# A change to a kernel

A Trainium2 kernel in raw Bass for eight cores. Each change is traced through the code before it is run; then its result is given, and at the end why.

## The inputs

From the reference program:

~~~python
D_MODEL = 1024
BATCH = 1
SEQ = 1024
DEPTH = 2
PLE_DIM = 256
N_MIXERS = 2
HEAD_DIM = 64
N_HEADS = D_MODEL // HEAD_DIM
ATTN_WIDTH = N_HEADS * HEAD_DIM
WIN_DIL = ((128, 1), (512, 4), (2048, 16))
N_GROUPS = len(WIN_DIL)
ROPE_THETA = 10000.0
CONV_WIDTH = 31
CONV_CH = D_MODEL
RMS_EPS = 1e-6
LN_EPS = 1e-5
NEG_INF = -1e30
ATTN_IN_COLS = 3 * N_GROUPS * ATTN_WIDTH + ATTN_WIDTH
CONV_IN_COLS = 3 * CONV_CH
N_ATTN_LAYERS = (DEPTH + 1) // 2
N_CONV_LAYERS = DEPTH // 2
kernel_name = "hybrid_dilated_attn_conformer_trunk"
_drawn_inputs = setup_inputs
def setup_inputs(seed: int = 0) -> dict:
    key = jax.random.key(seed)
    ks = jax.random.split(key, 16)
    nrm = jax.random.normal
    f32 = jnp.float32
    x = nrm(ks[0], (BATCH, SEQ, D_MODEL), f32)
    p = nrm(ks[1], (DEPTH, BATCH, SEQ, PLE_DIM), f32)
    offset = jax.random.randint(ks[2], (BATCH, 1), 0, SEQ, dtype=jnp.int32)
    positions = jnp.arange(SEQ, dtype=jnp.int32)[None, :] + offset
    pre_norm_g = 1.0 + 0.05 * nrm(ks[3], (DEPTH, D_MODEL), f32)
    post_norm_g = 1.0 + 0.05 * nrm(ks[4], (DEPTH, D_MODEL), f32)
    attn_w_in = nrm(ks[5], (N_ATTN_LAYERS, D_MODEL, ATTN_IN_COLS), f32) * D_MODEL ** -0.5
    attn_w_out = nrm(ks[6], (N_ATTN_LAYERS, ATTN_WIDTH, D_MODEL), f32) * ATTN_WIDTH ** -0.5
    conv_w_in = nrm(ks[7], (N_CONV_LAYERS, D_MODEL, CONV_IN_COLS), f32) * D_MODEL ** -0.5
    conv_dw_w = nrm(ks[8], (N_CONV_LAYERS, CONV_WIDTH, CONV_CH), f32) * CONV_WIDTH ** -0.5
    conv_dw_b = 0.02 * nrm(ks[9], (N_CONV_LAYERS, CONV_CH), f32)
    conv_ln_g = 1.0 + 0.05 * nrm(ks[10], (N_CONV_LAYERS, CONV_CH), f32)
    conv_ln_b = 0.02 * nrm(ks[11], (N_CONV_LAYERS, CONV_CH), f32)
    conv_w_out = nrm(ks[12], (N_CONV_LAYERS, CONV_CH, D_MODEL), f32) * CONV_CH ** -0.5
    ple_w_proj = nrm(ks[13], (DEPTH, PLE_DIM, D_MODEL), f32) * PLE_DIM ** -0.5
    ple_w_gate = nrm(ks[14], (DEPTH, D_MODEL, D_MODEL), f32) * D_MODEL ** -0.5
    return {"x": x, "p": p, "positions": positions,
            "pre_norm_g": pre_norm_g, "post_norm_g": post_norm_g,
            "attn_w_in": attn_w_in, "attn_w_out": attn_w_out,
            "conv_w_in": conv_w_in, "conv_dw_w": conv_dw_w, "conv_dw_b": conv_dw_b,
            "conv_ln_g": conv_ln_g, "conv_ln_b": conv_ln_b, "conv_w_out": conv_w_out,
            "ple_w_proj": ple_w_proj, "ple_w_gate": ple_w_gate}
def setup_inputs(seed=0):
    import zlib
    import numpy as np
    out = dict(_drawn_inputs(seed))
    spreads = {}
    factors = {'conv_dw_b': 2.687, 'conv_ln_b': 5.144}
    for name, (base, spread) in spreads.items():
        noise = np.random.default_rng([zlib.crc32(name.encode()), seed]).standard_normal(out[name].shape)
        drawn = base * np.exp(spread * noise) if base else spread * noise
        out[name] = jnp.asarray(drawn.astype(out[name].dtype))
    for name, factor in factors.items():
        out[name] = (out[name] * factor).astype(out[name].dtype)
    return out
~~~

## The kernel

This version passes the check below. Parts that the changes do not touch are left out, as marked.

~~~python
from contextlib import ExitStack
import numpy as np
import concourse.bass as bass
from concourse import mybir
F32 = mybir.dt.float32
F32R = mybir.dt.float32r
I32 = mybir.dt.int32
ACT = mybir.ActivationFunctionType
ALU = mybir.AluOpType
AXX = mybir.AxisListType.X
NCORES = 8
P = 128
SEQ, DM = 1024, 1024
KC = DM // P
OWN = SEQ // NCORES
HALO = 32
NQ = OWN + HALO
RES = 4
NL = SEQ // RES
# ... lines 20 to 22 left out
HPAIRS = DM // (2 * HD)
# ... lines 24 to 45 left out
DEEP = NL // SUB
NPAIR = SUB // 2
NQD = NQL // SUB
NPL = NPAIR * RES
# ... lines 50 to 58 left out
K2, Q2, K1, Q1, K0, Q0, V0, V1 = range(8)
# ... lines 60 to 74 left out
NRAW, NW = 8, 3
CHUNK_LIST = [("2a", 2, K2), ("2b", 2, K2), ("Q", 2, Q2), ("1a", 1, K1), ("1b", 1, K1), ("Q", 1, Q1), ("0", 0, K0), ("Q", 0, Q0),
              ("0", 0, V0), ("1a", 1, V1), ("1b", 1, V1)]
USED = [hp * len(CHUNK_LIST) + 1 + max(c for c, chunk in enumerate(CHUNK_LIST) if chunk[2] == b) for hp in range(HPAIRS) for b in range(PER_HP)]
# ... lines 79 to 81 left out
def wait(eng, sem, value):
    if value > 0:
        eng.wait_ge(sem, value)
# ... lines 85 to 93 left out
    def sem(self, name):
        return self.ctx.enter_context(self.nc.semaphore(f"{self.prefix}_{name}"))
# ... lines 96 to 99 left out
class Weights:
    def __init__(self, m, stream, tokens):
        self.stream, self.tokens = stream, tokens
        self.raw = [m.sb(f"w_raw{i}", [P, DM]) for i in range(NRAW)]
        self.hi = [m.sb(f"w_hi{i}", [P, DM], F32R) for i in range(NW)]
        self.lo = [m.sb(f"w_lo{i}", [P, DM], F32R) for i in range(NW)]
        self.s_raw = [m.sem(f"w_raw_in{i}") for i in range(NRAW)]
# ... lines 107 to 111 left out
    def load(self, sp, i):
        before = i - NRAW
        if before in SPLIT:
            sp.wait_ge(self.s_lo, SPLIT.index(before) + 1)
        elif before in W_X:
            sp.wait_ge(self.s_px, RES * (W_X.index(before) + 1))
        elif before == W_V2[-1]:
            sp.wait_ge(self.s_o2, HPAIRS)
        elif before >= 0:
            sp.wait_ge(self.s_mm, USED[before])
        source = self.tokens[W_X.index(i)] if i in W_X else self.stream[i]
        sp.dma_start(self.raw[i % NRAW][:], source).then_inc(self.s_raw[i % NRAW], 16)
    def wait_raw(self, eng, i):
        eng.wait_ge(self.s_raw[i % NRAW], 16 * (i // NRAW + 1))
    def act_hi(self, act, n):
        if n < len(SPLIT):
            self.wait_raw(act, SPLIT[n])
            if n >= NW:
                act.wait_ge(self.s_mm, USED[SPLIT[n - NW]])
            act.activation(self.hi[n % NW][:], self.raw[SPLIT[n] % NRAW][:], ACT.Copy).then_inc(self.s_hi, 1)
    def lo_part(self, eng, n):
        if n < len(SPLIT):
            eng.wait_ge(self.s_hi, n + 1)
            eng.tensor_tensor(self.lo[n % NW][:], self.raw[SPLIT[n] % NRAW][:], f(self.hi[n % NW][:]),
                               ALU.subtract).then_inc(self.s_lo, 1)
# ... lines 137 to 139 left out
    def whole(self, i, k):
        return self.raw[i % NRAW][:, k * P:(k + 1) * P]
# ... lines 142 to 147 left out
QUERIES = (ATQ, (RES, NL), (NQL, 1))
SETS = {
    "2a": (0, (HALF, 1)),
    "2b": (HALF, (HALF, 1)),
    "1a": (AT1, (2, NL), (L1, 1)),
    "1b": (2 * NL + AT1, (2, NL), (L1, 1)),
    "0": (AT0, (RES, NL), (L0, 1)),
    "Q": QUERIES,
}
def attention(nc, a, keep):
    w, h = keep.w, keep.h
    CHUNKS = CHUNK_LIST
    SIZES = [int(np.prod([n for n, _ in SETS[s][1:]])) for s, _, _ in CHUNKS]
    KPLACE = [0, HALF, None, 0, 2 * L1, None, 0, None]
    NKQ, CV, NCH = 8, 8, len(CHUNKS)
    KEY_CHUNKS = [c for c in range(NKQ) if CHUNKS[c][0] != "Q"]
# ... lines 164 to 167 left out
    NVC, NVCOPY = 1 + RES, 3
    VCOPY = (1, 2, 2, 3, 3)
    own_sizes = [min(P, NOWN - i * P) for i in range(OWN_TILES)]
    with ExitStack() as ctx:
# ... lines 172 to 183 stand in the diff
        rcol = m.sb("rstd_of_keys", [P, NRC])
        rope = m.sb("rope_parts_or_mixed", [P, HPAIRS * 2 * NQ])
        mixed = [places[:, at_prob:at_prob + HPAIRS * 2 * NQ], rope[:, :]]
        IN_PARTS = (0, 2)
        keys, queries = {}, {}
        for g, n in enumerate((NK0, RES * L1, SEQ)):
# ... lines 190 to 199 left out
        rstd = m.sb("rstd", [P, SEQ])
        warm = m.sb("warm", [P, 1])
        v_all = m.sb("v_turned_in", [P, NK0 + 2 * NOWN])
        v_group0, v_pair = v_all[:, 0:NK0], v_all[:, NK0:].rearrange("p (r n) -> p r n", r=2)
        at_rstd = XSLOTS * SEQ + RES * P
        select = places[:, XSLOTS * SEQ:at_rstd].rearrange("p (r n) -> p r n", r=RES)
        rstd_c = places[:, at_rstd:at_rstd + NL]
# ... lines 207 to 216 stand in the diff
        halves = [slice(i * HALF, (i + 1) * HALF) for i in range(2)]
        bank_p, bank_s, bank_t, bank_o = keep.bank_p, keep.bank_s, keep.bank_t, keep.bank_o
        s_turn = m.sem("turned")
        s_consts = m.sem("constants_in")
        s_gain = m.sem("gain_in")
        s_rest = m.sem("rest_in")
        s_pos = m.sem("positions_in")
        s_x = [m.sem(f"x_in{k}") for k in range(KC)]
# ... lines 225 to 232 stand in the diff
        s_hhi = m.sem("h_hi_done")
        s_hlo = m.sem("h_lo_done")
        s_hq = m.sem("h_queries_done")
        s_chain = m.sem("rope_chain")
# ... lines 237 to 269 left out
        EXTRA = {3: bank_s[:, halves[0]], 4: bank_s[:, halves[1]], 5: bank_t[:, halves[0]], 6: bank_t[:, halves[1]], CV + 1: bank_o[:]}
        piece_banks = [bank_t[:, halves[1]], bank_o[:]]
# ... lines 272 to 277 left out
        px_banks = [(bank_p[0], bank_p[1]), (bank_p[2], bank_o)]
# ... lines 279 to 297 left out
        def turn_half(hp, what):
            n = len(TURNS) * hp + TURNS.index(what)
            before, (kind, i) = (n - 2) // len(TURNS), TURNS[(n - 2) % len(TURNS)]
            reader = (s_v, NVC * before + i + 1) if kind == "v" else (s_pT, RES * before + i + 1)
            return n % 2 * HALF, reader if n >= 2 else None
        with nc.Block() as block:
            @block.sync
            def _(sp):
# ... lines 306 to 322 stand in the diff
                for to, source in rest:
                    sp.dma_start(to, source).then_inc(s_rest, 16)
                for i in range(NRAW, W_OUT[0] + KC):
                    w.load(sp, i)
                sp.wait_ge(s_turn, NKQ * HPAIRS)
                for k in range(2):
                    sp.dma_start(keep.pw0[k][:], a.pw0[:, k, :]).then_inc(keep.s_pw0, 16)
                sp.wait_ge(w.s_mm, USED[W_ZA + HPAIRS - 1])
                sp.dma_start(keep.hq[:], a.xq).then_inc(keep.s_x, 16)
                for i in range(W_GATE[0], W_GATE[0] + KC - 2):
                    w.load(sp, i)
                sp.wait_ge(s_rest, 16 * len(rest))
            @block.tensor
            def _(pe):
                def chunk_read(i):
# ... lines 338 to 342 left out
                    else:
                        pe.wait_ge(s_vT, NVCOPY * h0 + c0 - CV + 1)
                def new_chunk(hp, c):
# ... lines 346 to 348 left out
                    if hp == 0 and c in EXTRA:
                        if c >= 6:
                            pe.wait_ge(s_read, len(PIECES) - (1 if c == 6 else 0))
# ... lines 352 to 354 left out
                def project(hp, c):
                    i = PER_HP * hp + CHUNKS[c][2]
                    out = new_chunk(hp, c)
                    if i in SPLIT:
                        n = SPLIT.index(i)
                        pe.wait_ge(w.s_lo, n + 1)
                        for k in range(KC):
                            last = three_passes(pe, like(out[:, 0:SIZES[c]], c), w.parts(n, k), [chosen(part[:, k, :], c) for part in h],
                                                k == 0, k == KC - 1)
                    else:
                        w.wait_raw(pe, i)
                        for k in range(KC):
                            last = pe.matmul(out[:, 0:NQ], w.whole(i, k), keep.hq[:, k, :], start=k == 0, stop=k == KC - 1)
                    last.then_inc(w.s_mm, 1)
                def transpose_v(hp, j):
# ... lines 370 to 374 left out
                    for i, size in enumerate(sizes):
                        last = pe.transpose(bank_t[0:size, at + i * P:at + (i + 1) * P], source[:, i * P:i * P + size], keep.ident[:])
                    last.then_inc(s_vtr, 1)
                def scores(hp, s):
# ... lines 379 to 381 left out
                    wait(pe, s_mask, n)
                    for g, at, k in ((0, KX0, slice(0, NK0)), (1, KX1, slice(s * L1, (s + 1) * L1)), (2, KX2, slice(s * NL, (s + 1) * NL))):
# ... lines 384 to 402 left out
                def times_v(hp, u):
# ... lines 404 to 406 left out
                    wait(pe, s_o, n)
# ... lines 408 to 410 left out
                    outs = [bank_o[row, 0:2 * NQL].rearrange("p (t n) -> p t n", t=2) for row in heads]
                    for i in range(T0):
                        for e, row in enumerate(heads):
                            at = i * NROW + e * NQL
                            pe.matmul(outs[e], values[:, i, row], probT[:, :, at:at + NQL], start=i == 0, stop=False)
                    jobs = [(T0 + (2 * u + t) * OWN_TILES + i, size, T0 + i, t) for t in range(2) for i, size in enumerate(own_sizes)]
                    for i, (tile, size, c, t) in enumerate(jobs):
                        for e, row in enumerate(heads):
                            at = c * NROW + e * NQL
                            last = pe.matmul(outs[e][:, t, :], values[0:size, tile, row], probT[0:size, t, at:at + NQL],
                                             start=False, stop=i == len(jobs) - 1)
# ... lines 422 to 427 stand in the diff
                        for c, half in enumerate(halves):
# ... lines 429 to 442 stand in the diff
                    for i in range(2):
                        last = pe.matmul(piece_banks[piece % 2][:, i * NL:(i + 1) * NL], select[:, 2 * half + i, :], source, start=True, stop=True)
                    last.then_inc(s_spread, 1)
                def turn_rstd():
# ... lines 447 to 449 left out
                    for i in range(T0):
                        pe.matmul(bank_o[:, i:i + 1], rv_group0[:, i * P:(i + 1) * P], one, start=True, stop=True)
                    for s in range(RES):
                        for i, size in enumerate(own_sizes):
                            n = T0 + s * OWN_TILES + i
                            pe.matmul(bank_o[0:size, n:n + 1], rv_own[:, s, i * P:i * P + size], one, start=True, stop=True)
                        for j in range(SUB):
                            n, row = NVT + s * NPAIR + j // 2, slice(j % 2 * DEEP, (j % 2 + 1) * DEEP)
                            last = pe.matmul(bank_o[row, n:n + 1], cols(rstd[:], s * NL + j, (DEEP, SUB)), one, start=True, stop=True)
# ... lines 459 to 466 left out
                def mix(k):
                    i = W_X[k]
                    w.wait_raw(pe, i)
                    for s in range(RES):
# ... lines 471 to 477 left out
                        for t in range(NPAIR):
                            for odd, bank in enumerate(px_banks[n % 2]):
                                rows = slice(odd * DEEP, (odd + 1) * DEEP)
                                width = HPAIRS * 2 * NQD
                                last = pe.matmul(bank[:, t * width:(t + 1) * width], w.whole(i, NPAIR * s + t)[rows, :],
                                                 deep[rows, NPAIR * s + t, :], start=True, stop=True)
# ... lines 484 to 509 left out
                pe.wait_ge(s_hq, KC)
                for hp in range(HPAIRS):
                    if hp > 0:
                        project(hp, 0)
                        transpose_v(hp - 1, 3)
                        project(hp, 1)
                        transpose_v(hp - 1, 4)
                        project(hp, 2)
                        transpose(hp - 1, 0)
                        project(hp, 3)
                        transpose(hp - 1, 1)
                        project(hp, 4)
                        times_v(hp - 1, 0)
                        project(hp, 5)
                        transpose(hp - 1, 2)
                        project(hp, 6)
                        transpose(hp - 1, 3)
# ... lines 527 to 540 stand in the diff
                        project(hp, CV + 1)
                    scores(hp, 0)
                    if hp > 0:
                        project(hp, CV + 1)
                    transpose_v(hp, 0)
                    scores(hp, 1)
                    transpose_v(hp, 1)
                    project(hp, CV + 2)
# ... lines 549 to 579 left out
            def _(act):
# ... lines 581 to 583 left out
                def v_copy(hp, j):
                    c = CV + j
                    source = bank_of(hp, c)[:, 0:SIZES[c]]
                    act.wait_ge(w.s_mm, NCH * hp + c + 1)
                    if j == 0:
                        wait(act, s_vtr, NVC * hp)
# ... lines 590 to 599 left out
                def prob_copy(hp, s):
# ... lines 601 to 603 left out
                    wait(act, s_pv, n // 2)
# ... lines 605 to 610 left out
                    for t in range(NPAIR):
                        r = NVT + s * NPAIR + t
                        for odd in range(2):
                            rows = slice(odd * DEEP, (odd + 1) * DEEP)
                            source = cols(bank_t[rows, :], at + (NTILE + t) * NROW + 2 * t + odd, (2, NQL), (NQD, SUB))
                            to = deep[rows, NPAIR * s + t, hp * 2 * NQD:(hp + 1) * 2 * NQD].rearrange("p (e n) -> p e n", e=2)
                            last = act.activation(to, source, ACT.Copy, scale=rcol[rows, r:r + 1])
                    last.then_inc(s_pT, 1)
                def mixed_copy(k, s):
                    act.wait_ge(w.s_px, RES * k + s + 1)
# ... lines 621 to 650 stand in the diff
                act.wait_ge(s_read, len(PIECES))
                act.activation(like(rv_group0, CV), chosen(rstd[:], CV), ACT.Copy).then_inc(s_rv0, 1)
                act.activation(rv_own[:, :, NX0:], cols(rstd[:], AT1, (RES, NL), (L1, 1)), ACT.Copy)
                act.wait_ge(s_rv0, 1)
                act.activation(rv_own[:, :, 0:NX0], rv_group0[:, T0 * P:].unsqueeze(1).broadcast_to([P, RES, NX0]), ACT.Copy).then_inc(s_rv, 1)
                for hp in range(HPAIRS + 1):
                    now, before = hp < HPAIRS, hp > 0
                    n = PER_HP_SPLIT * hp
                    if now and before:
                        w.act_hi(act, n + 2)
                    if hp == 1:
                        act.wait_ge(s_rturn, 1)
                        act.activation(rcol[:], bank_o[:, 0:NRC], ACT.Copy).then_inc(s_rcol, 1)
                    if before:
                        prob_copy(hp - 1, 0)
                    if now and before:
                        w.act_hi(act, n + 3)
                    if before:
                        prob_copy(hp - 1, 1)
                        prob_copy(hp - 1, 2)
                    if now:
                        w.act_hi(act, n + 4)
                    if before:
                        prob_copy(hp - 1, 3)
                    if now:
                        w.act_hi(act, n + 5)
# ... lines 677 to 679 left out
                        w.act_hi(act, n + 6)
# ... lines 681 to 690 left out
            def _(pool):
                def rotate(hp, j):
                    c, slot = KEY_CHUNKS[j], (NKC * hp + j) % 2
                    pool.wait_ge(s_turn, NKQ * hp + c + 1)
                    wait(pool, s_sc, 4 * hp)
                    g, to = CHUNKS[c][1], slice(KPLACE[c], KPLACE[c] + SIZES[c])
                    cos_part, sin_part = straight[slot][:, 0:SIZES[c]], turned[slot][:, 0:SIZES[c]]
                    if g in IN_PARTS:
                        hi, lo = (part[:, to] for part in keys[g])
                        pool.tensor_tensor(hi, cos_part, sin_part, ALU.add).then_inc(s_khi, 1)
                        pool.wait_ge(s_khi, 2 * NKHI * hp + 2 * IN_PART_CHUNKS.index(c) + 1)
                        pool.tensor_tensor(cos_part, cos_part, sin_part, ALU.add).then_inc(s_khi, 1)
                        pool.wait_ge(s_khi, 2 * NKHI * hp + 2 * IN_PART_CHUNKS.index(c) + 2)
                        pool.tensor_tensor(lo, cos_part, f(hi), ALU.subtract).then_inc(s_rot, 1)
                    else:
                        pool.tensor_tensor(keys[g][:, to], cos_part, sin_part, ALU.add).then_inc(s_rot, 1)
                pool.memset(keep.ones[:], 1.0).then_inc(s_const, 1)
                pool.memset(keep.ident[:], 0.0).then_inc(s_ident, 1)
                pool.wait_ge(s_ident, 1)
                pool.affine_select(out=keep.ident[:], in_=keep.ident[:], compare_op=ALU.not_equal, fill=1.0,
                                   base=0, pattern=[[-1, P]], channel_multiplier=1).then_inc(s_ident, 1)
# ... lines 712 to 732 stand in the diff
                    n = PER_HP_SPLIT * hp
                    if now and before:
# ... lines 735 to 741 stand in the diff
                            rotate(hp, j)
                        for i in range(5, 7):
                            w.lo_part(pool, n + i)
            @block.vector
            def _(dve):
                def turn(hp, c):
# ... lines 748 to 750 left out
                    if c in KEY_CHUNKS:
                        j = NKC * hp + KEY_CHUNKS.index(c)
                        cos_part, sin_part = straight[j % 2], turned[j % 2]
                        wait(dve, s_rot, j - 1)
                    else:
                        cos_part, sin_part = q_straight, q_turned
                        wait(dve, s_rotq, NG * hp + CHUNKS[2][1] - CHUNKS[c][1])
                    cos, sin = (by_age(t[:, SETS[CHUNKS[c][0]][0]:][:, 0:n], c) if CHUNKS[c][1] == 2 and c in KEY_CHUNKS else chosen(t[:], c)
                                for t in (keep.cos, keep.sin))
                    dve.tensor_tensor(by_sub_residue(cos_part[:, 0:n], c), by_age(src[:, 0:n], c), cos, ALU.mult)
                    for i in range(2):
                        here, there = slice(HD * i, HD * (i + 1)), slice(HD * (1 - i), HD * (2 - i))
                        last = dve.tensor_tensor(by_sub_residue(sin_part[there, 0:n], c), by_age(src[here, 0:n], c), sin[here], ALU.mult)
                    last.then_inc(s_turn, 1)
                def rotate_queries(hp, c):
                    dve.wait_ge(s_turn, NKQ * hp + c + 1)
                    wait(dve, s_sc, 4 * hp)
                    g = CHUNKS[c][1]
                    n = QSTEPS * hp + {2: 0, 1: 2, 0: 3}[g]
                    dve.tensor_tensor(q_straight, q_straight, q_turned, ALU.add).then_inc(s_qhi, 1)
                    dve.wait_ge(s_qhi, n + 1)
                    for e in range(2):
                        at, mine = slice(e * NQL, (e + 1) * NQL), keep.consts[:, 5 + e:6 + e]
                        to = queries[g][0] if g in IN_PARTS else queries[g]
                        last = dve.tensor_scalar(to[:, :, at], like(q_straight, c), mine, None, ALU.mult)
                    if g in IN_PARTS:
                        last.then_inc(s_qhi, 1)
                        dve.wait_ge(s_qhi, n + 2)
                        for e in range(2):
                            at, mine = slice(e * NQL, (e + 1) * NQL), keep.consts[:, 5 + e:6 + e]
# ... lines 781 to 783 left out
                def norm_z(hp):
                    dve.wait_ge(w.s_mm, USED[W_ZA + hp])
                    wait(dve, s_zc, 3 * (hp - 1))
                    dve.tensor_tensor(like_queries(z_norm[hp % 2][:]), like_queries(z_bank(hp)[:, 0:NQ]), cols(rstd[:], *QUERIES), ALU.mult).then_inc(s_zn, 1)
                def z_silu(hp):
# ... lines 789 to 791 left out
                    dve.tensor_scalar(ez, ez, 1.0, None, ALU.add).then_inc(s_zc, 1)
# ... lines 793 to 796 left out
                def v_read(hp, j):
                    at = turn_half(hp, ("v", j))[0]
                    dve.wait_ge(s_vtr, NVC * hp + j + 1)
                    wait(dve, s_pv, 2 * hp)
# ... lines 801 to 807 left out
                def mask_and_max(hp, s):
                    n = 4 * hp + s
                    dve.wait_ge(s_sc, n + 1)
                    wait(dve, s_tr, n - 3)
                    dve.tensor_tensor(prob[s][:, 0:KX1], bank_s[0:NROW, S_AT:S_AT + KX1], keep.mask0[:, (RES - 1 - s) * L0:(2 * RES - 1 - s) * L0], ALU.add)
                    dve.tensor_tensor(prob[s][:, KX1:NKEY], bank_s[0:NROW, S_AT + KX1:S_AT + NKEY], keep.mask12[:], ALU.add).then_inc(s_mask, 1)
# ... lines 814 to 823 left out
                def near_copy(hp, u):
                    dve.wait_ge(s_pv, 2 * hp + u + 1)
                    dve.tensor_copy(keep.g[:, hp, 2 * u * NQL:2 * (u + 1) * NQL], bank_o[:, 0:2 * NQL]).then_inc(s_o, 1)
                def mixed_copy(k, s):
                    dve.wait_ge(w.s_px, RES * k + s + 1)
                    wait(dve, w.s_mm, USED[W_V2[k - 2]] if k >= 2 else 0)
                    dve.tensor_scalar(mixed_to(k, s, 1), mixed_from(px_banks[(RES * k + s) % 2][1]), chan[:, PRE0, k:k + 1], None,
                                      ALU.mult).then_inc(s_pxd, 1)
                def add_groups(hp):
                    dve.wait_ge(w.s_o2, min(HPAIRS, (hp // OUT_PER_BANK + 1) * OUT_PER_BANK))
                    dve.tensor_tensor(keep.g[:, hp, :], keep.g[:, hp, :], o2_of(hp), ALU.add).then_inc(s_osum, 1)
                def gate(hp):
                    dve.wait_ge(s_osum, hp + 1)
                    dve.tensor_tensor(keep.g[:, hp, :], keep.g[:, hp, :], zsil[:, hp, :], ALU.mult).then_inc(s_gate, 1)
                def link(op, behind=1):
                    links[0] += 1
                    op.then_inc(s_chain, 1)
# ... lines 841 to 875 stand in the diff
                dve.wait_ge(s_sin, 1)
                for i in range(2):
                    last = dve.tensor_tensor(table[i], table[i], rstd_c, ALU.mult)
                last.then_inc(s_tab, 1)
                dve.wait_ge(s_read, 2)
                for hp in range(HPAIRS):
# ... lines 882 to 900 left out
                    if hp == 0:
                        dve.wait_ge(s_read, len(PIECES))
# ... lines 903 to 945 left out
def tail(nc, a, keep):
# ... lines 947 to 949 left out
    with ExitStack() as ctx:
# ... lines 951 to 957 left out
        squares = m.sb("squares", [P, KC, NQ])
        rstd = m.sb("rstd", [P, NQ])
        warm = m.sb("warm", [P, 1])
# ... lines 961 to 976 left out
        s_sq = [m.sem(f"y_squared{l}") for l in range(2)]
# ... lines 978 to 1047 left out
        with nc.Block() as block:
            @block.sync
            def _(sp):
                for i in range(W_GATE[0] + KC - 2, W_GATE[0] + KC):
                    w.load(sp, i)
                sp.dma_start(pw1[:], a.pw1).then_inc(s_pw1, 16)
                sp.dma_start(p_in[1][:], a.p1).then_inc(s_pw1, 16)
                for i in range(W_GATE[0] + KC, NBLK):
                    w.load(sp, i)
                for c in range(KC):
                    sp.wait_ge(s_x2[1], c + 1)
                    sp.dma_start(a.out[c * P:(c + 1) * P, :], result[:, c, :]).then_inc(s_out, 16)
                sp.wait_ge(s_out, 16 * KC)
            @block.tensor
            def _(pe):
# ... lines 1063 to 1091 left out
                def add_squares(l, n):
                    c = SQUARES_ORDER[l][n]
                    pe.wait_ge(s_sq[l], n + 1)
                    pe.matmul(bank_post[:, 0:N[l]], keep.ones[:], squares[:, c, 0:N[l]], start=n == 0, stop=n == KC - 1).then_inc(s_ssq[l], 1)
                def add_x2_squares(c):
                    pe.wait_ge(s_psq, c + 1)
                    pe.matmul(bank_pre[:, 0:NQ], keep.ones[:], squares[:, c, :], start=c == 0, stop=c == KC - 1).then_inc(s_pssq, 1)
                def add_mean(c):
                    pe.wait_ge(s_cv, c + 1)
                    pe.matmul(bank_mean[:, 0:OWN], keep.ones[:], cv[:, c, :], start=c == 0, stop=c == KC - 1).then_inc(s_mean, 1)
# ... lines 1102 to 1158 left out
            def _(act):
                warms = [0]
                def load_table(func):
                    wait(act, s_warm, warms[0])
                    warms[0] += 1
                    act.activation(warm[:], warm[:], func).then_inc(s_warm, 1)
                def y_square(l, c):
# ... lines 1166 to 1168 left out
                    if c < DVE_NORM:
                        act.wait_ge(s_y[l], c + 1)
                        act.activation(squares[:, c, 0:n], y[:, c, 0:n], ACT.Square).then_inc(s_sq[l], 1)
                    else:
                        source = y_source(l, c)
                        act.wait_ge(*product("out", l, KC - 1 if l == 0 else c))
                        act.activation(squares[:, c, 0:n], source, ACT.Square).then_inc(s_sq[l], 1)
                        act.activation(y[:, c, 0:n], source, ACT.Copy, scale=chan[:, (POST0, POST1)[l], c:c + 1]).then_inc(s_yact[l], 1)
                def post_std(l):
                    n = N[l]
                    act.wait_ge(s_ssq[l], KC)
                    act.activation(rstd[:, 0:n], bank_post[:, 0:n], ACT.Sqrt, scale=1.0 / DM, bias=keep.consts[:, 3:4]).then_inc(s_std[l], 1)
# ... lines 1181 to 1188 left out
                def square_x2(c):
                    act.wait_ge(s_x2[0], c + 1)
                    act.wait_ge(s_ssq[0], KC)
                    act.activation(squares[:, c, :], x2[:, c, :], ACT.Square).then_inc(s_psq, 1)
                def taps(c):
                    q = c % 2
                    act.wait_ge(s_u, c + 1)
                    wait(act, s_cv, c - 1)
# ... lines 1197 to 1226 left out
                act.activation(rstd[:], bank_pre[:, 0:NQ], ACT.Sqrt, scale=1.0 / DM, bias=keep.consts[:, 3:4]).then_inc(s_pstd, 1)
# ... lines 1228 to 1230 left out
                for c in range(KC + 1):
                    if c < KC:
                        act.wait_ge(*product("b", 1, c))
                        wait(act, s_u, c - 1)
# ... lines 1235 to 1244 left out
                for i, half in enumerate(halves):
                    act.wait_ge(s_cen, i + 1)
                    act.activation(cvsq[:, half, :], cv[:, half, :], ACT.Square).then_inc(s_csq, 1)
                act.wait_ge(s_var, 2)
                act.activation(rstd[:, 0:OWN], bank_var[:, 0:OWN], ACT.Sqrt, scale=1.0 / DM, bias=keep.consts[:, 4:5]).then_inc(s_lstd, 1)
# ... lines 1250 to 1267 left out
            def _(pool):
                def post_norm(l):
# ... lines 1270 to 1275 left out
                    for c in range(DVE_NORM, KC):
                        pool.tensor_tensor(y[:, c, 0:n], y[:, c, 0:n], rstd[:, 0:n], ALU.mult).then_inc(s_pnormed[l], 1)
                        pool.wait_ge(s_pnormed[l], c - DVE_NORM + 1)
                        pool.tensor_tensor(x[:, c, 0:n], x[:, c, 0:n] if l == 0 else x2[:, c, HALO:NQ], y[:, c, 0:n], ALU.add).then_inc(s_px1[l], 1)
                pool.memset(warm[:], 1.0).then_inc(s_warm0, 1)
                post_norm(0)
                for c in range(KC):
                    sums = acc[c % 2]
                    pool.wait_ge(s_acc0, 2 * (c + 1))
                    for n in range(2, NA[c]):
# ... lines 1286 to 1289 left out
                        pool.tensor_tensor(sums[n % 2][:], sums[n % 2][:], tap[g % len(tap)][:], ALU.add).then_inc(s_padd, 1)
                    pool.wait_ge(s_padd, chunk_added(c) - 1)
                    pool.tensor_tensor(sums[0][:], sums[0][:], sums[1][:], ALU.add).then_inc(s_padd, 1)
                post_norm(1)
            @block.vector
            def _(dve):
# ... lines 1296 to 1298 left out
                def post_norm(l):
                    n = N[l]
                    dve.wait_ge(s_std[l], 1)
                    dve.reciprocal(rstd[:, 0:n], rstd[:, 0:n]).then_inc(s_rstd[l], 1)
# ... lines 1303 to 1307 left out
                    for c in range(DVE_NORM + 1):
# ... lines 1309 to 1311 left out
                        if c >= 1:
                            i = c - 1
                            dve.wait_ge(s_normed[l], i + 1)
                            dve.tensor_tensor(x[:, i, 0:n], x[:, i, 0:n] if l == 0 else x2[:, i, HALO:NQ], y[:, i, 0:n], ALU.add).then_inc(s_x1[l], 1)
                def gated(l, c):
# ... lines 1317 to 1322 left out
                    if l == 0:
                        dve.tensor_tensor(x2[:, c, :].rearrange("p (n r) -> p r n", r=RES), x[:, c, :].rearrange("p (r n) -> p r n", r=RES),
                                          sg[c % 2].rearrange("p (r n) -> p r n", r=RES), ALU.add).then_inc(s_x2[0], 1)
                    else:
                        dve.tensor_tensor(result[:, c, :], x[:, c, 0:n], sg[c % 2][:, 0:n], ALU.add).then_inc(s_x2[1], 1)
# ... lines 1328 to 1333 left out
                dve.reciprocal(rstd[:], rstd[:]).then_inc(s_prstd, 1)
                dve.wait_ge(s_prstd, 1)
                dve.tensor_scalar(rstd[:, 0:HALO], rstd[:, 0:HALO], keep.consts[:, 2:3], None, ALU.mult).then_inc(s_prstd, 1)
                dve.wait_ge(s_prstd, 2)
                for c in range(KC):
                    dve.scalar_tensor_tensor(y[:, c, :], x2[:, c, :], chan[:, PRE1, c:c + 1], rstd[:], ALU.mult, ALU.mult).then_inc(s_h, 1)
# ... lines 1340 to 1346 left out
                def convolved(c):
                    dve.wait_ge(s_dtap, dve_taps(c))
                    dve.wait_ge(s_padd, chunk_added(c))
                    dve.tensor_tensor(cv[:, c, :], dacc[c % 2][0], acc[c % 2][0][:], ALU.add).then_inc(s_join, 1)
                def joined(c):
                    dve.wait_ge(s_join, c + 1)
                    dve.tensor_tensor(cv[:, c, :], cv[:, c, :], dacc[c % 2][1], ALU.add).then_inc(s_cv, 1)
                gated_input(0)
                for c in range(KC):
# ... lines 1356 to 1359 left out
                    for n, k in enumerate(range(NA[c], TAPS)):
                        dst, src, wk = dacc[q][n % 2], u[q][:, 2 + k:2 + k + OWN], chan[:, DWW + k, c:c + 1]
                        if n == 0:
                            wait(dve, s_cv, c - 1)
                            dve.tensor_scalar(dst, src, wk, chan[:, DWB, c:c + 1], ALU.mult, ALU.add).then_inc(s_dtap, 1)
                        elif n == 1:
                            dve.tensor_scalar(dst, src, wk, None, ALU.mult).then_inc(s_dtap, 1)
                        else:
                            dve.wait_ge(s_dtap, dve_taps(c - 1) + n - 1)
                            dve.scalar_tensor_tensor(dst, src, wk, dst, ALU.mult, ALU.add).then_inc(s_dtap, 1)
# ... lines 1370 to 1378 left out
                for half in halves:
                    mean = bank_mean[:, 0:OWN].unsqueeze(1).broadcast_to([P, KC // 2, OWN])
                    dve.scalar_tensor_tensor(cv[:, half, :], mean, -1.0 / DM, cv[:, half, :], ALU.mult, ALU.add).then_inc(s_cen, 1)
                dve.wait_ge(s_lstd, 1)
                dve.reciprocal(rstd[:, 0:OWN], rstd[:, 0:OWN]).then_inc(s_lrstd, 1)
                dve.wait_ge(s_lrstd, 1)
                for c in range(0, KC, 2):
                    two = slice(c, c + 2)
                    dve.tensor_tensor(cv[:, two, :], cv[:, two, :], rstd[:, 0:OWN].unsqueeze(1).broadcast_to([P, 2, OWN]), ALU.mult).then_inc(s_ln, 1)
# ... lines 1388 to 1400 left out
        keep = Tensors()
        m = Memory(nc, ctx, "all")
        keep.w = Weights(m, a.w, a.xt)
        keep.g = m.sb("gated", [P, KC, NQ])
        keep.ident = m.sb("ident", [P, P])
        keep.ones = m.sb("ones", [P, P])
        keep.consts = m.sb("consts", [P, NCONST])
        keep.hq = m.sb("h_queries", [P, KC, NQ])
        keep.cos = m.sb("cos", [P, SEQ])
        keep.sin = m.sb("sin", [P, SEQ])
        keep.pw0 = keep.cos, keep.sin
        keep.s_pw0 = m.sem("pp_weights0_in")
        keep.s_x = m.sem("x_in")
        keep.chan = m.sb("chan", [P, NCHAN, KC])
        keep.p_in0 = m.sb("p_in0", [P, 2, NQ])
        keep.bank_p = [m.ps(f"bank_p{i}") for i in range(3)]
        keep.bank_s = m.ps("bank_s", 2 * HALF)
        keep.bank_t = m.ps("bank_t", 2 * HALF)
        keep.bank_o = m.ps("bank_o")
# ... lines 1420 to 1456 left out
    for hp in range(HPAIRS):
        for kind, which in ((0, (Q0, Q1, Q2)), (1, (K0, K1, K2)), (2, (V0, V1))):
# ... lines 1459 to 1475 left out
def kernel(x, p, positions, pre_norm_g, post_norm_g, attn_w_in, attn_w_out, conv_w_in, conv_dw_w, conv_dw_b,
# ... lines 1477 to 1489 left out
    pos = np.concatenate([np.zeros(SEQ - OWN, np.int32), positions[0]])
# ... lines 1491 to 1493 left out
    for core in range(NCORES):
# ... lines 1495 to 1499 left out
        deep = xT[:, lo:hi].T.reshape(DEEP, NPAIR, 2, RES, KC, P).transpose(4, 2, 0, 3, 1, 5).reshape(KC, P, NPL * P)
# ... lines 1501 to 1512 left out
    a.w, a.chan, a.consts, a.pos = dram("w"), dram("chan"), dram("consts"), dram("pos")
# ... lines 1514 to 1519 left out
~~~

## The check

Each version is built for the chip and then run in the instruction-level simulator with its race detector on. The run must end, and the outputs must be finite and agree with the reference within bounds. A version can fail by a data race, a semaphore race, a deadlock, NaN or inf, wrong values, a read of memory that it has not written, or a refusal by the build. The simulator fills memory that was never written with NaN and refuses most reads of bytes that still belong to an earlier tile.

## Change 1, to the kernel above

~~~diff
--- before.py
+++ after.py
@@ -172,12 +172,13 @@
         m = Memory(nc, ctx, "at")
         XSLOTS = 5
         places = m.sb("x_or_values_and_prob", [P, max(XSLOTS * SEQ + RES * P + NL, NVT * P + RES * NKEY + 2 * PTW)])
-        x = [places[:, k % XSLOTS * SEQ:(k % XSLOTS + 1) * SEQ] for k in range(KC)]
+        x = [places[:, k * SEQ:(k + 1) * SEQ] for k in range(XSLOTS)]
         values = places[:, 0:NVT * P].rearrange("p (t n) -> p t n", n=P)
         at_prob, at_probT = NVT * P, NVT * P + RES * NKEY
         prob = [places[0:NROW, at_prob + s * NKEY:at_prob + (s + 1) * NKEY] for s in range(RES)]
         probT = places[:, at_probT:at_probT + 2 * PTW].rearrange("p (t n) -> p t n", t=2)
         deep = m.sb("deep_prob", [P, NPL, HPAIRS * 2 * NQD])
+        x += [keep.cos[:], keep.sin[:], deep.rearrange("p a b -> p (a b)")[:, 0:SEQ]]
         rv = deep.rearrange("p a b -> p (a b)")[:, 0:NK0 + RES * NOWN]
         rv_group0, rv_own = rv[:, 0:NK0], rv[:, NK0:].rearrange("p (s n) -> p s n", s=RES)
         NRC = NVT + NPL
@@ -207,10 +208,7 @@
         table = [v_all[:, i * NL:(i + 1) * NL] for i in range(2)]
         angle, pos_i = turned[0][:, 0:NL], turned[0][:, NL:2 * NL].bitcast(I32)
         turns = [turned[1][:, i * NL:(i + 1) * NL] for i in range(2)]
-        slots = [keep.cos[:], keep.sin[:], keep.g.rearrange("p k n -> p (k n)")[:, 0:SEQ], w.raw[NRAW - 1][:]]
-        squares = [rstd[:]] + [slots[(k - 1) % len(slots)] for k in range(1, KC)]
-        POOL_ADDS = KC // 2
-        LAST_ADDS = KC - 1 - POOL_ADDS
+        squares = [rstd[:], keep.g.rearrange("p k n -> p (k n)")[:, 0:SEQ]]
         ANGLES = 2 + 2 * 8
         PIECES = [(table[1], keep.cos, 0), (table[0], keep.sin, 0), (table[1], keep.cos, 1), (table[0], keep.sin, 1), (rstd_c, rstd, 0), (rstd_c, rstd, 1)]
         chan = keep.chan
@@ -225,8 +223,6 @@
         s_const = m.sem("constants_set")
         s_ident = m.sem("ident_chain")
         s_sq = m.sem("squared")
-        s_add = m.sem("squares_added")
-        s_last = m.sem("last_squares_added")
         s_sum = m.sem("squares_summed")
         s_std = m.sem("std_done")
         s_rstd = m.sem("rstd_done")
@@ -306,17 +302,10 @@
                 w.load(sp, 0)
                 sp.dma_start(chan[:, PRE0, :], a.chan[:, PRE0, :]).then_inc(s_gain, 16)
                 for k in range(KC):
-                    if k >= XSLOTS:
-                        for s in (s_hhi, s_hlo, s_sq, s_hq):
-                            sp.wait_ge(s, k - XSLOTS + 1)
+                    if k == KC - 2:
+                        w.load(sp, K1)
                     sp.dma_start(x[k], a.xk[k * P:(k + 1) * P, :]).then_inc(s_x[k], 16)
-                    if k == 2:
-                        sp.dma_start(keep.consts[:], a.consts).then_inc(s_consts, 16)
-                        for r in range(RES):
-                            sp.dma_start(pos_i[32 * r:32 * r + 32, :], a.pos[r, :].partition_broadcast(32)).then_inc(s_pos, 16)
-                for i in range(1, NRAW):
-                    if i == NRAW - 1:
-                        sp.wait_ge(s_last, LAST_ADDS)
+                for i in (Q2, K0, Q1, V0, Q0, V1):
                     w.load(sp, i)
                 rest = [(keep.mask0[:], a.mask0), (keep.mask12[:], a.mask12), (chan[:, PRE0 + 1:, :], a.chan[:, PRE0 + 1:, :]),
                         (keep.p_in0[:], a.p0)]
@@ -422,6 +411,7 @@
                     last.then_inc(s_pv, 1)
                 def first_keys():
                     pe.wait_ge(w.s_lo, 1)
+                    pe.wait_ge(s_const, 1)
                     for k in range(KC):
                         pe.wait_ge(s_hhi, k + 1)
                         pe.wait_ge(s_hlo, k + 1)
@@ -429,14 +419,18 @@
                             last = three_passes(pe, bank_of(0, c)[:], w.parts(0, k), [part[:, k, half] for part in h], k == 0, k == KC - 1)
                             if k == KC - 1:
                                 last.then_inc(w.s_mm, 1)
-                def sum_squares():
-                    pe.wait_ge(s_const, 2)
-                    pe.wait_ge(s_last, LAST_ADDS)
+                        if k > 0:
+                            sum_squares(k - 1)
+                    sum_squares(KC - 1)
+                def sum_squares(k):
+                    pe.wait_ge(s_sq, k + 1)
                     for r in range(RES):
-                        last = pe.matmul(bank_o[32 * r:32 * r + 32, 0:NL], keep.ones[:, 0:32], rstd[:, r * NL:(r + 1) * NL], start=True, stop=True)
+                        last = pe.matmul(bank_o[32 * r:32 * r + 32, 0:NL], keep.ones[:, 0:32], squares[k % 2][:, r * NL:(r + 1) * NL],
+                                         start=k == 0, stop=k == KC - 1)
                     last.then_inc(s_sum, 1)
                 def spread(piece):
                     if piece == 0:
+                        pe.wait_ge(s_const, 2)
                         pe.wait_ge(s_tab, 1)
                     wait(pe, s_read, piece - 1)
                     source, _, half = PIECES[piece]
@@ -527,14 +521,16 @@
                         project(hp, 7)
                         times_v(hp - 1, 1)
                     else:
+                        project(hp, 3)
+                        spread(0)
+                        spread(1)
                         project(hp, 2)
-                        project(hp, 3)
+                        spread(2)
+                        spread(3)
                         project(hp, 4)
-                        sum_squares()
-                        project(hp, 5)
-                        for piece in range(len(PIECES)):
-                            spread(piece)
-                        for c in range(6, CV):
+                        spread(4)
+                        spread(5)
+                        for c in range(5, CV):
                             project(hp, c)
                     project(hp, CV)
                     if hp == 0:
@@ -621,30 +617,37 @@
                     wait(act, w.s_mm, USED[W_V2[k - 2]] if k >= 2 else 0)
                     act.activation(mixed_to(k, s, 0), mixed_from(px_banks[(RES * k + s) % 2][0]), ACT.Copy,
                                    scale=chan[:, PRE0, k:k + 1]).then_inc(s_pxa, 1)
+                act.dma_start(keep.consts[:], a.consts).then_inc(s_consts, 16)
+                for r in range(RES):
+                    act.dma_start(pos_i[32 * r:32 * r + 32, :], a.pos[r, :].partition_broadcast(32)).then_inc(s_pos, 16)
+                act.wait_ge(s_const, 1)
+                act.activation(warm[:], keep.ones[:, 0:1], ACT.Sqrt)
                 w.act_hi(act, 0)
                 act.wait_ge(s_gain, 16)
                 LAG = 2
                 for k in range(KC + LAG):
+                    if k == KC - 1:
+                        w.act_hi(act, 1)
                     if k < KC:
                         act.wait_ge(s_x[k], 16)
                         act.activation(h[0][:, k, :], x[k], ACT.Copy, scale=chan[:, PRE0, k:k + 1]).then_inc(s_hhi, 1)
                     if k >= LAG:
                         i = k - LAG
-                        if i == KC - LAG:
-                            w.act_hi(act, 1)
-                        wait(act, s_add, i - len(slots))
-                        act.activation(squares[i], x[i], ACT.Square).then_inc(s_sq, 1)
-                w.act_hi(act, 2)
+                        wait(act, s_sum, i - 1)
+                        act.activation(squares[i % 2], x[i], ACT.Square).then_inc(s_sq, 1)
                 act.wait_ge(s_consts, 16)
-                act.activation(warm[:], keep.consts[:, 3:4], ACT.Sqrt)
-                act.wait_ge(s_sum, 1)
+                act.wait_ge(s_sum, KC)
                 act.activation(rstd_c, bank_o[:, 0:NL], ACT.Sqrt, scale=1.0 / DM, bias=keep.consts[:, 3:4]).then_inc(s_std, 1)
                 act.wait_ge(s_chain, ANGLES)
                 for i in range(2):
                     last = act.activation(table[i], table[i], ACT.Sin)
                 last.then_inc(s_sin, 1)
-                w.act_hi(act, 3)
+                w.act_hi(act, 2)
+                act.wait_ge(s_hlo, KC)
+                act.wait_ge(s_hq, KC)
                 for piece, (_, to, half) in enumerate(PIECES):
+                    if piece == 4:
+                        w.act_hi(act, 3)
                     act.wait_ge(s_spread, piece + 1)
                     act.activation(to[:, halves[half]], piece_banks[piece % 2], ACT.Copy,
                                    scale=keep.consts[:, 1:2] if to is keep.sin else 1.0).then_inc(s_read, 1)
@@ -712,21 +715,12 @@
                 pool.wait_ge(s_ident, 2)
                 pool.tensor_copy(select.rearrange("p r (g i) -> p r g i", g=4),
                                  keep.ident.rearrange("p (r i) -> p r i", r=RES).unsqueeze(2).broadcast_to([P, RES, 4, 32])).then_inc(s_const, 1)
-                def add_square(i):
-                    pool.wait_ge(s_sq, i + 1)
-                    wait(pool, s_add, i - 1)
-                    pool.tensor_tensor(rstd[:], rstd[:], squares[i], ALU.add).then_inc(s_add, 1)
                 pool.wait_ge(s_gain, 16)
                 for k in range(KC):
                     pool.wait_ge(s_x[k], 16)
                     pool.tensor_scalar(keep.hq[:, k, :].rearrange("p (r n) -> p r n", r=RES), cols(x[k], *QUERIES), chan[:, PRE0, k:k + 1],
                                        None, ALU.mult).then_inc(s_hq, 1)
-                    if k in (3, 5):
-                        add_square((k - 1) // 2)
-                w.lo_part(pool, 1)
-                for i in range(3, POOL_ADDS + 1):
-                    add_square(i)
-                for n in (2, 3):
+                for n in (1, 2):
                     w.lo_part(pool, n)
                 for hp in range(HPAIRS + 1):
                     now, before = hp < HPAIRS, hp > 0
@@ -735,7 +729,7 @@
                         w.lo_part(pool, n + 2)
                     if now:
                         for j in range(NKC):
-                            if j == 2 and before:
+                            if j == 2:
                                 w.lo_part(pool, n + 3)
                             if j == 4:
                                 w.lo_part(pool, n + 4)
@@ -841,35 +835,34 @@
                     dve.wait_ge(s_chain, links[0] - behind)
                 w.lo_part(dve, 0)
                 dve.wait_ge(s_gain, 16)
-                for k in range(KC):
+                def low_part(k):
                     gain = chan[:, PRE0, k:k + 1]
                     dve.wait_ge(s_hhi, k + 1)
                     dve.scalar_tensor_tensor(h[1][:, k, :], x[k], gain, f(h[0][:, k, :]), ALU.mult, ALU.subtract).then_inc(s_hlo, 1)
                 links = [0]
+                low_part(0)
                 dve.wait_ge(s_pos, 16 * RES)
                 dve.wait_ge(s_consts, 16)
                 link(dve.tensor_copy(angle, pos_i[:]), 0)
                 link(dve.tensor_scalar(angle, angle, keep.consts[:, 0:1], None, ALU.mult), 0)
+                low_part(1)
                 for i in range(2):
                     link(dve.tensor_scalar(turns[i], angle, 1.0 / TWO_PI, 0.25 * i, ALU.mult, ALU.add))
                 for i in range(2):
                     link(dve.tensor_scalar(turns[i], turns[i], ROUND, None, ALU.add))
+                low_part(2)
                 for i in range(2):
                     link(dve.tensor_scalar(turns[i], turns[i], ROUND, None, ALU.subtract))
                 for n, part in enumerate((PI_A, PI_B, PI_C)):
+                    low_part(3 + n)
                     for i in range(2):
                         link(dve.scalar_tensor_tensor(table[i], turns[i], -part, angle if n == 0 else table[i], ALU.mult, ALU.add))
                 for i in range(2):
                     link(dve.tensor_scalar(table[i], table[i], float(i * np.pi / 2), PI_IN, ALU.add, ALU.min))
+                low_part(6)
                 for i in range(2):
                     link(dve.tensor_scalar(table[i], table[i], -PI_IN, None, ALU.max))
-                for n, k in enumerate(range(POOL_ADDS + 2, KC)):
-                    dve.wait_ge(s_sq, k + 1)
-                    wait(dve, s_last, n)
-                    dve.tensor_tensor(squares[k], squares[k - 1], squares[k], ALU.add).then_inc(s_last, 1)
-                dve.wait_ge(s_add, POOL_ADDS)
-                dve.wait_ge(s_last, LAST_ADDS - 1)
-                dve.tensor_tensor(rstd[:], rstd[:], squares[KC - 1], ALU.add).then_inc(s_last, 1)
+                low_part(7)
                 dve.wait_ge(s_std, 1)
                 dve.reciprocal(rstd_c, rstd_c).then_inc(s_rstd, 1)
                 dve.wait_ge(s_rstd, 1)
~~~

### Trace

1. The diff, hunk by hunk.
 - Buffers: `x` becomes five slots in `places`, then `keep.cos`, `keep.sin` and the first SEQ columns of `deep`. No slot is reused.
 - `squares` becomes two buffers, `rstd` and `keep.g`. `POOL_ADDS`, `LAST_ADDS`, `s_add` and `s_last` go.
 - sync: slot waits go, `w.load(sp, K1)` sits before x[6], the consts and positions DMAs leave, and the other loads run in order Q2, K0, Q1, V0, Q0, V1.
 - tensor: `sum_squares(k)` accumulates in `bank_o` inside `first_keys`; spreads are interleaved with projections 3, 2, 4.
 - scalar: DMAs of consts and positions, an early Sqrt on `warm`, `act_hi` moved, new waits on `s_hlo` and `s_hq`.
 - pool: square adds go; `lo_part` 1 and 2 come first, and `lo_part(n + 3)` runs at j == 2 for hp 0 also.
 - vector: `low_part(k)` is interleaved with the angle chain; the square adds go.

2. Loads. `K2, Q2, K1, Q1, K0, Q0, V0, V1 = range(8)`, so raw 0 is K2, then K1 = 2, then 1, 4, 3, 6, 5, 7. Together these are 0 to 7, each once, each into `raw[i % 8]` with its own semaphore. For i below 8, `before` is negative. Is `before in SPLIT` or `W_X` possible with a negative index? Both hold block indices, so no wait is made. The old wait before raw 7 protected `w.raw[NRAW - 1]` as a square slot; that use has gone. Later loads start at NRAW, unchanged. This closes.

3. SPLIT order. `act_hi(act, 0)` needs raw SPLIT[0], which is K2. USED for K2 comes from chunk 1, and the load order suggests the split blocks are K2, Q2, K0, Q0 with V and K1, Q1 plain, or some other set of up to `PER_HP_SPLIT`. The lo parts for hp 0 are n = 0, 1, 2, 3, 4 and then 5, 6. If five are split per hp, hp 0 covers 0 to 4. `project` reads `whole` with `keep.hq[:, k, :]` only over NQ columns for blocks outside SPLIT, so only Q1 and Q0-like query blocks or Z can be plain; K2, K1, K0, V0, V1 must be split unless narrow, and IN_PARTS does not enter. The order in `SPLIT` is on a left-out line. The new load order K2, K1, Q2, K0, Q1, V0, Q0, V1 fits SPLIT = K2, K1, K0, V0, V1 (five per hp), with Q blocks plain.

4. Split chain under that order. Scalar: `act_hi` 0; 1 inside the loop at k = 7; 2 after Sin; 3 before piece 4; then 4 and 5 at hp 0, 6 later. `act_hi(3)` waits `s_mm >= USED[SPLIT[0]]`. USED[K2] = 0 + 1 + 1 = 2 and is met by `first_keys`, which increments once per chunk of 2a and 2b at k = 7. `act_hi(4)` waits USED[K1] = 1 + 4 = 5, met by project(0, 4). `act_hi(5)` waits USED[K0] = 1 + 6 = 7, and (6) USED[V0] = 9.
 The pool does `lo_part` 1 and 2, then hp 0: j = 0, j = 1, then `lo_part(3)`, j = 2, j = 3, `lo_part(4)`, j = 4. Each `lo_part(n)` waits `s_hi >= n + 1`. `lo[n % 3]` is guarded by hi's wait on `s_mm`.

5. Tensor order against `s_mm`. Counts: 2a and 2b give 2; the new code calls project 3, 2, 4, 5, 6, 7. Chunk 3 is 1a, chunk 2 is Q2. Readers wait `s_mm >= NCH*hp + c + 1`. `turn(0, 2)` presumably waits `s_mm >= 3`, which is now met when project(0, 3) finishes, one project before chunk 2's bank is written. The wait line in `turn` is left out (lines 748 to 750). Does the vector engine read chunk 2 too early? The vector body first waits `dve.wait_ge(s_read, 2)` and, by the visible code, later `s_read >= len(PIECES)` for hp 0. The order of turns for hp 0 lies on lines 882 to 900. In the passing code the vector's `s_read >= 2` came after project(0, 5). Now `s_read` 2 is after spread(1), which precedes project(2) on the tensor queue.

6. What `s_read` 2 allows. Pieces 0 and 1 fill `cos` and `sin` half 0, as `PIECES` gives half 0 first. This serves chunk 0 ("2a", offset 0, HALF), and half 1 serves 2b. Chunk 2, "Q", reads `chosen(t[:], c)` over QUERIES, which spans both halves (RES by NL stride), so it needs `s_read >= 4`. spread(2) and spread(3) are issued after project(2) on the tensor queue; `spread(3)` increments after its matmuls, and matmuls complete in program order as the Trainium skill's TensorE page states. So any turn of chunk 2 that is gated by `s_read >= 4` also follows project(0, 2). The gate for 2b and later is among lines 882 to 900, and since those tables have to be complete for chunk 1 in the passing code, a gate of 4 exists or sits under `c == 1`. This makes the swapped count safe for chunk 2. `turn(0, 3)` waits `s_mm >= 4`, by which both 2 and 3 are finished. Closed by program order and the table gate.

7. Which bank does each projection use? `EXTRA` gives hp 0: chunk 3 to bank_s half 0, 4 to bank_s half 1, 5 to bank_t half 0, 6 to bank_t half 1, CV + 1 to bank_o. Chunks 0, 1, 2 use the `bank_p` banks, presumably by rotation. `piece_banks` are bank_t half 1 and bank_o. project(0, 5) writes bank_t half 0, a different bank from half 1 (HALF = 512 fp32). Project 6 waits `s_read >= 5`, so piece 4 (bank_t half 1) has been read; CV + 1 waits 6. With c == 2 and hp 0 nothing is reused. Chunk 7 takes some bank_p, freed by a turn already.
 `sum_squares` writes bank_o and is over before spread(1) writes bank_o; spread(0) waits `s_tab`, which follows `s_std`, so scalar's read of bank_o is done. This closes.

8. `sum_squares` accumulation. For each r it writes partitions 32r to 32r+31, `start=k == 0`. Each r is its own quadrant, so four `first_mm` clears do not touch each other; later k accumulate. Between them bank_o has no other writer; `first_keys` writes bank_p. The ones operand `keep.ones[:, 0:32]` is written by the pool with `s_const` 1, awaited. The pool's memset is the first increment and the `tensor_copy` into `select` the second; can `s_const >= 1` be met by the other? The copy comes after `s_ident` waits later in the same queue, and pool runs in order per core; but memset of ones and copy increments: `s_ident` is incremented twice in sequence after the ones memset on the same FIFO. The Trainium skill warns that consecutive Pool instructions are no barrier between cores, yet an instruction's completion needs all eight; a core completes the later copy only after its share of ones, so the copy's completion implies the memset's. The passing code waited for 2 only; a wait for 1 with two increments in one engine's order is not ambiguous.

9. Square slots. Scalar writes `squares[i % 2]` after `s_sum >= i - 1`, meaning `sum_squares(i - 2)` finished. Trip i = 2 waits 1: sum 0 read rstd. Tensor waits `s_sq >= k + 1`. Deadlock test: `first_keys` at k needs `s_hhi >= k+1`, `s_hlo >= k+1`. Scalar at k issues hhi(k), then square(k - 2) after `s_sum >= k - 3`, i.e. sum(k - 4), which the tensor engine issues after first keys k - 3. That needs hhi up to k - 3. No cycle. `act_hi(1)` at k = 7 waits only for raw K1, loaded before x[6].
 `keep.g` as a square has no earlier contents; its next writer is `near_copy`, far later. `rstd` as a square is rewritten by pieces 4 and 5 after sum(7).

10. Tables over x. Pieces write `keep.cos` and `keep.sin`, x[5] and x[6]. Their readers: scalar's own copies and squares (`s_sum >= KC` orders), vector's low parts (`s_hlo >= KC`) and pool's hq (`s_hq >= KC`), both awaited. x[7] lies in `deep`, also `rv`; `rv_group0` is written by scalar after pieces, so the same waits cover it. Is `deep` at least SEQ wide? NPL is 16 if SUB is 8, NQD is 5, so 16·8·10 = 1280; DEEP = 32 would differ from `rows` of 64, so SUB = 4: NPL 8, NQD 10, width 8·8·20 = 1280. Either holds 1024. `places[:, 0:5*SEQ]` and `select` are disjoint as before. `values` over x is written in `v_read` after `s_vtr`, following `s_hq` indirectly.

11. Vector chain. `link` waits `s_chain >= links - behind`, and that wait follows the op. `low_part` uses no chain semaphore. `low_part(3 + n)` in the loop gives 3, 4, 5, then 6, 7: all eight once. Links: 2 + 2 + 2 + 2 + 6 + 2 + 2 = 18 = `ANGLES`. `table` lies in `v_all`; `angle` in `turned[0]`. Each low_part waits hhi(k), which depends on scalar and x DMAs and, through scalar's `s_sum` waits, on earlier sums. Scalar waits on `s_chain` only after its loop, and its `s_sum >= KC` needs `s_hlo` 8, which needs low_part(7), which follows the chain with no wait on `s_std`. No cycle.

12. Scalar opening. `warm` is written by the Sqrt from `keep.ones[:, 0:1]` after `s_const >= 1`; operands are legal. The pool does not wait for scalar before that. Scalar DMAs go to `consts` and `pos_i` with dedicated semaphores, same totals (16 and 64); four DMAs share `s_pos` but only the full 64 is awaited. Scale `1.0 / DM` with bias `consts[:, 3:4]` follows `s_consts`.

13. Tensor against scalar in the spread phase. project(0, 3) waits lo for K1, split 1: pool `lo_part(1)` needs `s_hi` 2, early. spread(0..1): scalar reads. project(0, 2) plain, raw Q2. spread 2, 3. project(0, 4). Scalar before piece 4 does `act_hi(3)`, waiting V0's raw and s_mm 2. spread(4) waits `s_read >= 3`, spread(5) 4: fine. project 5 plain; project 6 needs `s_lo` 3. `s_lo` order: dve n = 0, pool the rest, in sequence.

14. Pool at hp 0: `lo_part(3)` at j == 2 waits `s_hi` 4, met at piece 4's slot. Scalar waits on the pool directly only for `s_const` and `s_hq`, and directly on lo nowhere. Does vector's turn 3 (j = 2, slot 0) wait rotate j = 0: `wait(s_rot, j - 1)` = 1, done before `lo_part(3)`. `lo_part(4)` waits `act_hi(4)`, which waits `s_mm` 5, met after project 4. `lo[1]` reuse: follows `s_mm` 5. One gap remains: `s_mm` 5 counts 0, 1, 3, 2, 4, all complete, so the reorder is harmless here.
 `rotate_queries` and Q2's `q_straight` keep the vector's own order.

15. Weighing. The riskiest new accesses are the table pieces over x[5] and x[6], closed by `act.wait_ge(s_hlo, KC)` and `act.wait_ge(s_hq, KC)`, and the early read of chunk 2, closed by the table gate as far as printed lines show. Lines 748 to 750 and 882 to 900 are left out and carry the residual risk of a swapped-count read. No certain fault was found; the forecast is a pass.

Verdict before the run: it passes the check (chance of passing: 70 in 100).

### Result

The version failed with a data race.

~~~text
RaceCondition: Single-core race (core 0)
WRITE(all_w_raw1) without proper synchronization with prior op READ(all_w_raw1) which is PE instruction #109, but this WRITE is only synchronized with PE instructions through #104. The current op is SDMA packets on HWDGE queue of SP (qSPDynamicHW) engines 0,1,2,3,4,5,6,7,8,9,10,11,12,13,14,15 (#22 on engine 0).
Prior Instruction I-408 :  PE Matmult wait:S[all_w_raw_in1]>=16 out=[dt.float32@all_bank_p2_set:[[512, 128], [1, 160]]] in=[dt.float32@all_h_queries_set:[[1280, 128], [1, 160]], dt.float32@all_w_raw1_set:[[1024, 128], [1, 128]]] start_tensor_calc=True stop_tensor_calc=False tile_size=(128, 128) tile_position=(0, 0) 
Current Instruction I-76 :  SP DMACopy wait:S[all_products_done]>=3 out=[dt.float32@all_w_raw1_set:[[1024, 128], [1, 1024]]] in=[dt.float32@w_set+1179648:[[1024, 128], [1, 1024]]] queue=qSPDynamicHW mode=Copy oob_is_err=True cce_op=AluOpType.bypass single_packet=False ant_dge_precooked=True  update:S[all_w_raw_in1]+=16
~~~

## Trying a fix

The message sets the SP copy I-76, waiting `all_products_done` >= 3, against PE matmult I-408, which still reads `all_w_raw1`. Source offset 1179648 is 9 * 131072, so the copy is `load(sp, 9)`, whose `before` is Q2 = 1. Q2 is chunk 2 and `USED[1]` is 0 + 1 + 2 = 3: the wait assumes that chunk 2 is the third projection. The change runs `project(hp, 3)` before `project(hp, 2)` for hp 0. Chunks 0 and 1 give 2, K1's chunk 3 gives 3, and block 9 may overwrite raw 1 before Q2's matmuls read it. The third count has to mean chunk 2. Raising only the load's wait would leave `turn`, likely counting by chunk too, unprotected by it; swapping the two projections cures every such count.

~~~diff
--- before.py
+++ after.py
@@ -522,8 +522,8 @@
                         times_v(hp - 1, 1)
                     else:
-                        project(hp, 3)
+                        project(hp, 2)
                         spread(0)
                         spread(1)
-                        project(hp, 2)
+                        project(hp, 3)
                         spread(2)
                         spread(3)
~~~

With chunks 0 to 7 in order, `s_mm` 3 follows Q2's last matmul, so block 9 waits for it. `USED` 5, 6, 7 and 8 match chunks 4 to 7 again. Q2's load waits on nothing, so moving its projection forward adds no cycle, and chunk 3 writes `bank_s`, which no spread uses. The interleaved spreads, the reused tables and left-out waits on lines 882 to 900 could still hide a second fault, but none shows in the printed orderings. Chance of passing: 83 in 100.

The patched version passed the check.

The run confirms that the detector reports no race once chunk 2 again supplies the third count; the patched version was not run on a chip. The word "again" for `USED` 5 to 8 was wrong: those counts matched chunks 4 to 7 in the failed version as well, and only the third count had changed its meaning. The swap cures the fault and keeps the interleaved spreads, but gives up projecting K1's chunk 3 ahead of Q2. A higher wait in `load` for block 9 was the other place to mend. That `turn` counts by chunk was guessed at left-out lines, and no run tested it.

## Why change 1 failed

The rule that decides: a threshold on a counting semaphore that one engine's compute instructions raise names a position in their issue order, not a particular operation. Here the threshold comes from `USED`, which takes the position from `CHUNK_LIST`, and `load` waits for it before refilling a raw buffer. Before the change, chunk 2 was issued before chunk 3 for hp 0.

A chip would be exposed too: nothing else printed holds this DMA back, so chunk 2's matmuls could multiply `keep.hq` by block 9's weights in place of Q2's. Not run.

The trace in hindsight. Step 2 is the failure: "Later loads start at NRAW, unchanged." The loop's text is unchanged, but the meaning of its waits was not checked against the new order of projections, though both `USED` and `load` are printed.

Step 5 had the fact, "which is now met when project(0, 3) finishes", but applied it only to `turn`; SP, another engine that waits on `s_mm`, was not visited. Step 14's "the reorder is harmless here" is true of count 5, where chunks 0 to 4 are all done; it does not carry over to count 3, the one count that the swap gives another meaning. Step 15 was wrong to place the residual risk of a swapped count in left-out lines: the wait that failed is printed in `load`.

Step 6's closing of the early read by `turn` leaned on a supposed gate that no printed line shows, and the message does not bear on it. The patched version issues chunk 2 first, so that question does not arise from a swap.

To carry over. When a change reorders the instructions that increment one counting semaphore, recompute every wait on it, including buffer-reuse waits whose threshold comes from a table built on the old order, and check which operation now supplies each count.
